# A change to a kernel

A Trainium2 kernel in raw Bass. Each change is traced through the code before it is run; then its result is given, and at the end why.

## The inputs

From the reference program:

~~~python
D_MODEL = 2048
BATCH = 1
SEQ = 512
DEPTH = 1
MIX_WIDTH = D_MODEL
ATTN_WIDTH = D_MODEL // 2
CONV_WIDTH = MIX_WIDTH - ATTN_WIDTH
DIFF_HEAD_DIM = 64
N_DIFF_HEADS = ATTN_WIDTH // (2 * DIFF_HEAD_DIM)
DIFF_V_DIM = 2 * DIFF_HEAD_DIM
Q_BLOCK = 128
CONV_K = 3
IN_COLS = 3 * ATTN_WIDTH + 3 * CONV_WIDTH
PEER_HEADS = 8
PEER_N_KEYS = 128
PEER_N_EXPERTS = PEER_N_KEYS * PEER_N_KEYS
PEER_QUERY_DIM = 256
PEER_HALF = PEER_QUERY_DIM // 2
PEER_TOPK = 16
TOKEN_BLOCK = 128
EPS = 1e-6
kernel_name = "hymba_diffattn_shortconv_peer"
_drawn_inputs = setup_inputs
def setup_inputs(seed: int = 0) -> dict:
    key = jax.random.key(seed)
    ks = jax.random.split(key, 17)
    def nrm(k, shape, scale):
        return jax.random.normal(k, shape, jnp.float32) * scale
    return {
        "x": nrm(ks[0], (BATCH, SEQ, D_MODEL), 1.0),
        "attn_norm_g": 1.0 + nrm(ks[1], (DEPTH, D_MODEL), 0.02),
        "w_in": nrm(ks[2], (DEPTH, D_MODEL, IN_COLS), D_MODEL ** -0.5),
        "q_norm_g": 1.0 + nrm(ks[3], (DEPTH, DIFF_HEAD_DIM), 0.02),
        "k_norm_g": 1.0 + nrm(ks[4], (DEPTH, DIFF_HEAD_DIM), 0.02),
        "lambda_q1": nrm(ks[5], (DEPTH, DIFF_HEAD_DIM), 0.1),
        "lambda_k1": nrm(ks[6], (DEPTH, DIFF_HEAD_DIM), 0.1),
        "lambda_q2": nrm(ks[7], (DEPTH, DIFF_HEAD_DIM), 0.1),
        "lambda_k2": nrm(ks[8], (DEPTH, DIFF_HEAD_DIM), 0.1),
        "subln_g": 1.0 + nrm(ks[9], (DEPTH, DIFF_V_DIM), 0.02),
        "conv_w": nrm(ks[10], (DEPTH, CONV_K, CONV_WIDTH), CONV_K ** -0.5),
        "w_out": nrm(ks[11], (DEPTH, MIX_WIDTH, D_MODEL), MIX_WIDTH ** -0.5),
        "ffn_norm_g": 1.0 + nrm(ks[12], (DEPTH, D_MODEL), 0.02),
        "peer_w_q": nrm(ks[13], (DEPTH, D_MODEL, PEER_HEADS * PEER_QUERY_DIM), D_MODEL ** -0.5),
        "peer_subkeys": nrm(ks[14], (DEPTH, PEER_HEADS, 2, PEER_N_KEYS, PEER_HALF), PEER_HALF ** -0.5),
        "peer_u": nrm(ks[15], (DEPTH, PEER_N_EXPERTS, D_MODEL), D_MODEL ** -0.5),
        "peer_v": nrm(ks[16], (DEPTH, PEER_N_EXPERTS, D_MODEL), 0.5),
    }
def setup_inputs(seed=0):
    import zlib
    import numpy as np
    out = dict(_drawn_inputs(seed))
    spreads = {}
    factors = {'k_norm_g': 3.005, 'lambda_q1': 156.227, 'subln_g': 2.811, 'ffn_norm_g': 2.93}
    for name, (base, spread) in spreads.items():
        noise = np.random.default_rng([zlib.crc32(name.encode()), seed]).standard_normal(out[name].shape)
        drawn = base * np.exp(spread * noise) if base else spread * noise
        out[name] = __import__('jax').numpy.asarray(drawn.astype(out[name].dtype))
    for name, factor in factors.items():
        out[name] = (out[name] * factor).astype(out[name].dtype)
    return out
~~~

## The kernel

This version passes the check below. Parts that the changes do not touch are left out, as marked.

~~~python
from contextlib import ExitStack
import math
import concourse.bass as bass
from concourse import mybir
F32 = mybir.dt.float32
F32R = mybir.dt.float32r
U32 = mybir.dt.uint32
ALU = mybir.AluOpType
ACT = mybir.ActivationFunctionType
AX = mybir.AxisListType
P = 128
SEQ = 512
D = 2048
KT = D // P
# ... lines 15 to 22 left out
CHUNK = 512
PEER_HEADS = 8
N_KEYS = 128
N_EXPERTS = N_KEYS * N_KEYS
HALF = 128
TOPK = 16
SWEPT = SEQ - P
SWEPT_BLOCKS = TB - 1
TILES = N_EXPERTS // P
QUARTER = KT // 4
# ... lines 33 to 38 left out
RING = 8
# ... lines 40 to 42 left out
PAIRS = TILES // 2
GROUP = 4
GROUP_RING = 2
FIRST_ADDED = 7
LATE_AHEAD = RING // 2
# ... lines 48 to 54 left out
MOVED = [TILES - 4 + n - EXTRA_TILES[(n + 1) * (HEADS - 1) - 1] for n in range(len(EXTRA_AT))]
# ... lines 56 to 85 left out
assert TILES == PEER_HEADS * TOPK
# ... lines 87 to 114 left out
class Steps:
# ... lines 116 to 126 left out
    def leave(self, trips):
        assert self.n - self.first == self.per, f"{self.n - self.first} steps, not {self.per}"
        self.base = self.outside + (trips - 1) * self.per
def decoder_layer(nc, x, attn_norm_g, w_in, q_norm_g, k_norm_g, lambda_q1, lambda_k1, lambda_q2, lambda_k2,
                  subln_g, conv_w, w_out, ffn_norm_g, peer_w_q, peer_subkeys, peer_u, peer_v, out):
    ctx = ExitStack()
    with ctx:
# ... lines 134 to 152 left out
        hT_hi = at("hT_hi", 0, [P, KT, SEQ], F32R)
        hT_lo = at("hT_lo", 32, [P, KT, SEQ], F32R)
        mix_hi, mix_lo, h2T_hi = hT_hi, hT_lo, hT_hi
# ... lines 156 to 169 left out
        wi_lo = [at(f"wi_lo{i}", 112 + 8 * i, [P, QUARTER, CHUNK], F32R) for i in range(2)]
# ... lines 171 to 173 left out
        wo_lo = [at(f"wo_lo{i}", kb, [P, QUARTER, CHUNK], F32R) for i, kb in enumerate((96, 176))]
# ... lines 175 to 184 left out
        w_hi = [at(f"w_hi{i}", 144 + 8 * i, [P, QUARTER, CHUNK], F32R) for i in range(2)]
        w_raw = [at(f"w_raw{i}", 160 + 8 * i, [P, QUARTER, CHUNK]) for i in range(2)]
# ... lines 187 to 197 left out
        v_ring = [at(f"v_ring{i}", 8 * i if i < 4 else 112 + 8 * i, [P, D]) for i in range(RING)]
# ... lines 199 to 224 left out
        wo0_hi = nc.alloc_sbuf_tensor_at("wo0_hi", [P, QUARTER, CHUNK], F32R, offset=late)
        wo0_lo = nc.alloc_sbuf_tensor_at("wo0_lo", [P, QUARTER, CHUNK], F32R, offset=late + 8 * KB)
# ... lines 227 to 260 left out
        pair = sb("pair", [P, 2, TOPK], U32)
# ... lines 262 to 280 left out
        def v_raw(h, b):
            return v_one[:, :] if isinstance(h, int) and h == 0 and b < 2 else v_two[b // 2 % 2][:, b % 2, :]
        def pair_of(pair, first):
            half = pair % (GROUP // 2)
            return grid_rows[pair // (GROUP // 2) % GROUP_RING][:, 2 * half:2 * half + 2, first:first + GRID]
        def products_of(pair):
            return pair_of(pair, 0)
        def gates_of(pair):
            return pair_of(pair, GRID)
        products_one = nc.dram_tensor("products_one", (N_EXPERTS * P, 1), F32, kind="Internal").ap()
        products_one_v = products_one.rearrange("(e t) o -> e (t o)", t=P)
        grid = nc.dram_tensor("grid", (N_EXPERTS * ROW, 1), F32, kind="Internal").ap()
        grid_v = grid.rearrange("(e t) o -> e (t o)", t=ROW)
        uT_all = nc.dram_tensor("uT_all", (TURNED * P, D), F32, kind="Internal").ap()
        mix_all = nc.dram_tensor("mix_all", (KT, P, SEQ), F32, kind="Internal").ap()
        x_mid = nc.dram_tensor("x_mid", (SWEPT_BLOCKS, P, D), F32, kind="Internal").ap()
        ps = ctx.enter_context(nc.psum_tensor("ps", [P, 8, CHUNK], F32))
        def turned_bank(n, t, b):
            return ps[:, b if (n, t) == (1, 1) else 4 + b, :]
        ps_dense = [ps[:, TB * i:TB * i + TB, :].rearrange("p b n -> p (b n)") for i in range(DENSE)]
        ps_pq = ps[:, 6, :]
        ps_early = {(0, 0): ps[:, 0, :], (0, 1): ps[:, 1, :], (1, 0): ps[:, 2, :], (1, 1): ps[:, 5, :]}
        ps_keysT = ps[:, 7, 0:2 * P].rearrange("p (c n) -> p c n", c=2)
        ps_key_scores = [ps[:, 7 - c, :].rearrange("p (t n) -> p t n", t=TB) for c in range(2)]
        uT_rows = [u_tile[b][:, :].rearrange("p (a k e) -> p k a e", a=QUADS, e=QUAD) for b in range(2)]
        ps_uT = [ps[:, 2 * i:2 * i + 2, :].rearrange("p b (k e) -> p (b k) e", k=4) for i in range(2)]
        const_step = sem("const_step")
        x_in = sems("x_in", TB)
        gain_in = sem("gain_in")
        vec_in = sem("vec_in")
        vec_turned = sem("vec_turned")
        lam_step = sem("lam_step")
        ssq_ready = sem("ssq_ready")
        mean_ready = sem("mean_ready")
        rstd_ready = sem("rstd_ready")
        h_ready = sem("h_ready")
        hT_ps = sem("hT_ps")
        hT_hi_ready = sem("hT_hi_ready")
        hT_ready = sem("hT_ready")
# ... lines 320 to 323 left out
        proj_done = sems("proj_done", TB)
        proj_kept = sems("proj_kept", TB)
# ... lines 326 to 393 left out
        v_in = sems("v_in", RING)
# ... lines 395 to 401 left out
        group_in = sems("group_in", GROUP_RING)
        weights_ready = sem("weights_ready")
# ... lines 404 to 413 left out
            return 2 * k + 1, k
        def odd_of_head(j, m):
            k = NEAR_HEADS + 2 * j + m
            return 2 * k + 1, k
        def extra(j, n):
            return TOPK * j + EXTRA_AT[n] + (j + 2) // 8 * MOVED[n], ODD_TURNED + n * (HEADS - 1) + j
        def store_turned(engine, pair, row, stored):
            rows = uT_all[bass.ds(row * P, P), :].rearrange("(r d) (a m) -> a d r m", r=QUADS, a=QUADS)
            for a in range(QUADS):
                engine.dma_start(rows[a], seg_turned[pair][QUAD * a:QUAD * (a + 1), :, :, :].rearrange("d r k e -> d r (k e)"))\
                    .then_inc(stored, 16)
        def half_place(j, i):
            place = extra(j, i // 2 - 2) if i >= 4 else odd_of_head(j, 1 + i // 2)
            return place, i % 2
        def half_of_head(i):
            return HALF_PLACES[i][0]
        def halves_turned(j, i):
            return 4 * (NEAR_HEADS + 1) + 2 * (HALVES_A_HEAD * j + i)
        @nc_block.sync
        def _(sp):
            def load_quarter(weights, c, q, order):
                rows = slice(QUARTER * order[q], QUARTER * (order[q] + 1))
                sp.dma_start(w_raw[q % 2][:, :, :],
                             weights[:, rows, bass.ds(c * CHUNK, CHUNK)])\
                    .then_inc(w_in_raw[q % 2], 16)
            def load_rows(pair, tile):
                sp.dma_start(seg_rows[pair][:, :], u_table[bass.ds(tile * P, P), :]).then_inc(seg_in[pair], 16)
            def load_half(x, tile, half):
                cols = slice(half * D // HALVES, (half + 1) * D // HALVES)
                sp.dma_start(half_rows[x][:, :], u_table[bass.ds(tile * P, P), cols]).then_inc(half_in[x], 16)
            def next_half(j, i):
                (tile, _), half = half_place(j, i)
                sp.wait_ge(seg_ready[NEAR], halves_turned(j, i) - 2 * TURNED_SINCE[i])
                load_half(half_of_head(i), tile, half)
            def keep_turned(pair, n, place, then=None):
                sp.wait_ge(seg_ready[pair], 4 * n + 4)
# ... lines 450 to 513 left out
            for t in range(TB):
# ... lines 515 to 517 left out
                elif t == 1:
# ... lines 519 to 535 left out
            for t in range(TB):
                sp.wait_ge(proj_done[t], QKV_CHUNKS)
# ... lines 538 to 546 left out
            def load_mix(q):
                sp.dma_start(mixT[:, QUARTER * q:QUARTER * (q + 1), :],
                             mix_all[QUARTER * q:QUARTER * (q + 1)].rearrange("k p t -> p k t")).then_inc(mix_in[q], 16)
            sp.wait_ge(o_stored, 16 * QUARTER)
            sp.wait_ge(qk_normed, 2 * HEADS)
            sp.wait_ge(av_done[1], 2 * (HEADS - 1))
            sp.dma_start(wo_raw0, w_out_v[:, 0:QUARTER, 0:CHUNK]).then_inc(w_in_raw[0], 16)
            sp.dma_start(mix0_raw, mix_all[0:QUARTER].rearrange("k p t -> p k t")).then_inc(mix_in[0], 16)
            sp.wait_ge(w_ready, 4 * QKV_CHUNKS + 1)
            sp.dma_start(wo_raw0, w_out_v[:, QUARTER * MIX_ORDER[1]:QUARTER * (MIX_ORDER[1] + 1), 0:CHUNK])\
# ... lines 557 to 595 left out
            def load_group(i, group):
                rows = bass.ds(group * GROUP * P, GROUP * P)
                sp.dma_start(grid_rows[i][:, :, :].rearrange("p j t -> p (j t)"),
                             grid_v[rows, :].rearrange("(p j) t -> p (j t)", j=GROUP)).then_inc(group_in[i], 16)
            def sweep(i, choosing, last_head=False):
                for b in range(TOPK):
# ... lines 602 to 604 left out
                    elif last >= 0:
# ... lines 606 to 635 left out
            for b in range(2):
                sp.wait_ge(uT_half1_ps[b], turned_by_pe(b, TILES))
            load_two(0, 1)
            for b in range(2):
                sp.wait_ge(u_used[b], TILES // 2)
            load_group(1, 1)
            sp.dma_start(x_one[:, :], x_mid[0]).then_inc(x_in[1], 16)
            for b in range(2):
                sp.wait_ge(swept_stored[b], 32 * TILES // 2)
            def dense(h, first=False, last=False):
                for b in range(TOPK):
                    group = TOPK // GROUP * h + b // GROUP
                    if b % 2 == 1 and not (last and b + GROUP >= TOPK):
                        sp.wait_ge(v_lo_ready, TOPK * h + b + 1)
                        if first and b == 1:
                            for n in range(2):
                                sp.wait_ge(v0_used[n], TILES // 2)
                        load_two(group + 1, b // 2 % 2)
                    if b % GROUP == 1 and not (last and b // GROUP + GROUP_RING >= TOPK // GROUP):
                        sp.wait_ge(a_lo_ready, TOPK // 2 * h + b // 2 + 2)
                        load_group(b // GROUP % GROUP_RING, group + GROUP_RING)
# ... lines 657 to 660 left out
            sp.wait_ge(v0_used[0], TILES // 2)
            sp.wait_ge(v0_used[1], TILES // 2)
# ... lines 663 to 665 left out
            sp.wait_ge(v_used, TILES)
# ... lines 667 to 674 left out
        def _(pool):
# ... lines 676 to 768 left out
            for i in range(PEER_HEADS):
                pool.wait_ge(chosen, TB * i + 1)
                for b in range(TOPK):
                    c = TOPK * i + b
                    gather_u0(c)
                    if 0 < c <= SUMS_CAUGHT_UP:
                        gather_v0(c - 1)
                    if c >= SUMS_CAUGHT_UP:
                        gather_v0(c)
                    if c == 1:
                        for n in range(14, ZERO_DMAS):
                            zero_cells(n)
                    for h, n in scatters_beside(c):
                        if n == 0:
                            pool.wait_ge(gates_ready, 3 * h + 3)
                            pool.wait_ge(grid_done, 16 * (ZERO_DMAS + h * DENSE * TOPK))
                            pool.sem_inc(past_wait, 1)
                        d, col = n % DENSE, h * TOPK + n // DENSE
                        pool.indirect_dma_start(
                            out=grid,
                            out_offset=bass.IndirectOffsetOnAxis(ap=grid_cells[:, d, col:col + 1], axis=0),
                            in_=gates[:, 2 + d, col:col + 1], in_offset=None, compute_op=ALU.add)\
                            .then_inc(grid_done, 16)
            def fetch_product(h, s):
                col = h * TOPK + s
                pool.indirect_dma_start(
                    out=dots[:, s:s + 1], out_offset=None, in_=products_one,
                    in_offset=bass.IndirectOffsetOnAxis(ap=cells[:, col:col + 1], axis=0))\
                    .then_inc(cells_in, 16)
            def gather_v(h, s):
                c = h * TOPK + s
                ahead = RING if c < TILES - RING else LATE_AHEAD
                if c >= RING:
                    pool.wait_ge(v_used, c - ahead + 1)
                    pool.sem_inc(past_wait, 1)
                pool.indirect_dma_start(out=v_ring[s % RING][:, :], out_offset=None, in_=v_table,
                                        in_offset=slot(1, h, s)).then_inc(v_in[s % RING], 16)
            for b in range(2):
                pool.wait_ge(swept[b], TILES // 2)
            for s in range(2):
                gather_v(0, s)
            pool.wait_ge(chosen, TB * PEER_HEADS + 1)
            for b in range(2):
                pool.wait_ge(swept_stored[b], 32 * TILES // 2)
            for s in range(TOPK):
                fetch_product(0, s)
            for s in range(2, RING):
                gather_v(0, s)
            for h in range(PEER_HEADS):
                if h < PEER_HEADS - 1:
                    pool.wait_ge(acts_ready, h + 1)
                for s in range(RING, TOPK):
                    gather_v(h, s)
                    if h < PEER_HEADS - 1:
                        fetch_product(h + 1, 2 * (s - RING))
                        fetch_product(h + 1, 2 * (s - RING) + 1)
                if h < PEER_HEADS - 1:
                    for s in range(RING):
                        gather_v(h + 1, s)
        @nc_block.scalar
        def _(act):
            def square(n, t):
                if n == 0:
                    act.wait_ge(x_in[t], 16)
                else:
                    act.wait_ge(out_added[t], OUT_CHUNKS)
                nc.scalar.activation(h_rows[:, t, :], x_rows[:, t, :], ACT.Square,
                                     accum_out=ssq[:, n * TB + t:n * TB + t + 1]).then_inc(ssq_ready, 1)
            def high(n, t):
                act.wait_ge(hT_ps, n * TB + t + 1)
                for b in range(4):
                    nc.scalar.activation(hT_hi[:, 4 * b:4 * b + 4, t * P:(t + 1) * P],
                                         turned_bank(n, t, b).rearrange("p (k t) -> p k t", k=4),
                                         ACT.Copy).then_inc(hT_hi_ready, 1)
            def split_weights(c, q, before, done):
                n = c + before
                act.wait_ge(w_in_raw[q % 2], 16 * (2 * n + q // 2 + 1))
                if isinstance(c, int) and (c, before) == (0, QKV_CHUNKS) and q < 2:
                    for x in (LEFT, RIGHT):
                        act.wait_ge(half_kept[x], 16 * QUADS * (HALF_STORES[x] + HALF_USES[x]))
                    nc.scalar.activation((wo0_hi if q == 0 else w_hi[1])[:, :, :], wo_raw0, ACT.Copy).then_inc(w_hi_ready, 1)
                    return
                act.wait_ge(*((w_used[q - 2], n + 1) if q >= 2 else (w_used[2], n) if q == 0 else (done[TB - 1], c)))
                nc.scalar.activation(w_hi[q % 2][:, :, :], w_raw[q % 2][:, :, :], ACT.Copy).then_inc(w_hi_ready, 1)
            def split_wi(c, q):
                split_weights(c, q, 0, proj_done)
            def keep_qkv(c):
                for t in (0, 2):
                    act.wait_ge(proj_done[t], c + 1)
                    nc.scalar.activation(qkv[:, t, bass.ds(c * CHUNK, CHUNK)], ps[:, t, :], ACT.Copy)\
                        .then_inc(proj_kept[t], 1)
            def split_wc(j, p):
                act.wait_ge(wc_in[p % 2], 16 * (PIECES // 2 * j + p // 2 + 1))
                before_j, before = (j, p - PIECE_RING) if p >= PIECE_RING else (j - 1, p + PIECE_RING)
                if not (isinstance(before_j, int) and before_j < 0):
                    act.wait_ge(*((wc_half_used, PIECES // 2 * before_j + before // 2 + 1) if before % 2 == 0
                                  else (conv_done[before // 2], before_j + 1)))
                nc.scalar.activation(wc_hi[:, p % PIECE_RING, :, :], wc_raw[p % 2][:, :, :], ACT.Copy)\
                    .then_inc(wc_hi_ready, 1)
            chunks = QKV_CHUNKS
            square(0, 0)
            square(0, 1)
            high(0, 0)
            split_wi(0, 0)
            square(0, 2)
            high(0, 1)
            square(0, 3)
            split_wi(0, 1)
            high(0, 2)
            high(0, 3)
            act.wait_ge(lam_step, 1)
            nc.scalar.activation(lam[:, 2:4], lam[:, 0:2], ACT.Exp).then_inc(lam_step, 1)
            with act.Fori(0, chunks - 1) as c:
                split_wi(c, 2)
                split_wi(c, 3)
                split_wi(c + 1, 0)
                keep_qkv(c)
                split_wi(c + 1, 1)
            split_wi(chunks - 1, 2)
            split_wi(chunks - 1, 3)
            act.wait_ge(seg_stored[FAR], 16 * QUADS * FAR_QKV)
            for p in range(PIECE_RING - 1):
# ... lines 891 to 896 left out
            def split_mix(q):
# ... lines 898 to 901 left out
                nc.scalar.activation(mix_hi[:, QUARTER * q:QUARTER * (q + 1), :],
                                     mixT[:, QUARTER * q:QUARTER * (q + 1), :], ACT.Copy).then_inc(mix_hi_ready, 1)
            def mix_o(j):
                act.wait_ge(oT_ps, j + 1)
                nc.scalar.activation(o_mix, ps[:, 6, :], ACT.Copy, scale=vec[:, V_SUB:V_SUB + 1]).then_inc(o_out, 1)
            def head(j, first, last):
# ... lines 908 to 913 left out
                def keep_aT(qb):
                    act.wait_ge(a_turned[qb % 2], 2 * j + qb // 2 + 1)
                    act.wait_ge(av_done[qb % 2], 2 * j + qb // 2)
                    nc.scalar.activation(aT[:, qb % 2, 0:(qb + 1) * P], ps[:, 6, 0:(qb + 1) * P], ACT.Copy)\
# ... lines 918 to 921 left out
                for i in range(2):
                    act.wait_ge(qkT_ps, 2 * j + i + 1)
                    nc.scalar.activation(qkT[:, i, :], ps[:, 6 + i, :], ACT.Copy,
# ... lines 925 to 933 left out
                nc.scalar.activation(c_sb, ps[:, 1, :], ACT.Copy).then_inc(cb_kept, 1)
# ... lines 935 to 945 left out
                nc.scalar.activation(b_sb, ps[:, 0, :], ACT.Copy).then_inc(cb_kept, 1)
# ... lines 947 to 954 left out
                nc.scalar.activation(o_sq, ps[:, 7, :], ACT.Square).then_inc(o_squared, 1)
# ... lines 956 to 968 left out
            nc.scalar.activation(mix_hi[:, 0:QUARTER, :], mix0_hi.bitcast(F32), ACT.Copy).then_inc(mix0_kept, 1)
            nc.scalar.activation(mix_lo[:, 0:QUARTER, :], mix0_lo.bitcast(F32), ACT.Copy).then_inc(mix0_kept, 1)
# ... lines 971 to 990 left out
            def split_wq(h, c, early=False):
# ... lines 992 to 994 left out
                elif (h, c) == (1, 1):
# ... lines 996 to 1004 left out
            high(1, 0)
            high(1, 1)
            square(1, 3)
            for t in range(2, TB):
                high(1, t)
# ... lines 1010 to 1060 left out
            def sweep(i, querying, choosing, last=False):
                for b in range(TOPK):
# ... lines 1063 to 1085 left out
                    nc.scalar.activation(products[b % 2][:, :], ps[:, 4 + b % 2, 0:SWEPT], ACT.Gelu)\
# ... lines 1087 to 1106 left out
            def split_v(h, b, c):
                if isinstance(h, int) and h == 0 and b < 2:
                    act.wait_ge(v_one_in, 16 * (b + 1))
                elif b // 2 % 2 == 0:
# ... lines 1111 to 1114 left out
            def split_pair(pair, i):
                act.wait_ge(weights_ready, pair + 1)
                nc.scalar.activation(a_hi[i % 2][:, :, :], products_of(i), ACT.Copy).then_inc(a_hi_ready, 1)
# ... lines 1118 to 1125 left out
            def dense(h, first, last):
                for b in range(TOPK):
                    pair = TOPK // 2 * h + b // 2
                    ahead = not (last and b >= TOPK - 2)
                    if not (first and b == 0):
                        if first and b == 1:
                            for n in range(2):
                                act.wait_ge(swept[n], TILES // 2)
# ... lines 1134 to 1136 left out
                    if first and b == 2:
                        act.wait_ge(u_used[1], TILES // 2)
                        split_pair(1, 1)
                        gelu0(TILES - 1)
# ... lines 1141 to 1147 left out
        def _(dve):
            v = nc.vector
            steps = Steps(dve, dve_step)
            link, done = steps.link, steps.done
            def past():
                dve.sem_inc(past_wait, 1)
            def mean(n, t):
                i = n * TB + t
                dve.wait_ge(ssq_ready, i + 1)
                v.tensor_scalar(rstd[:, i:i + 1], ssq[:, i:i + 1], 1.0 / D, EPS, ALU.mult, ALU.add)\
                    .then_inc(mean_ready, 1)
            def scale(n, t):
                i = n * TB + t
                dve.wait_ge(rstd_ready, n * HEAD_MEANS + i + 1)
                if t == 0:
                    dve.wait_ge(gain_in, 16 * (n + 1))
                v.scalar_tensor_tensor(out=h_rows[:, t, :], in0=x_rows[:, t, :], scalar=rstd[:, i:i + 1],
                                       in1=gains[n], op0=ALU.mult, op1=ALU.mult).then_inc(h_ready, 1)
            def low(n, t):
                i = n * TB + t
                dve.wait_ge(hT_ps, i + 1)
                for b in range(4):
                    bank = turned_bank(n, t, b).rearrange("p (k t) -> p k t", k=4)
                    part = slice(4 * b, 4 * b + 4), slice(t * P, (t + 1) * P)
                    target = hT_lo if n == 0 else h2T_lo
                    dve.wait_ge(hT_hi_ready, 4 * i + b + 1)
                    v.tensor_tensor(target[:, *part], bank, hT_hi[:, *part].bitcast(F32), ALU.subtract)\
                        .then_inc(hT_ready, 1)
            def split_weights(c, q, before, w_lo):
                dve.wait_ge(w_hi_ready, 4 * (c + before) + q + 1)
                v.tensor_tensor(w_lo[q % 2][:, :, :], w_raw[q % 2][:, :, :], w_hi[q % 2][:, :, :].bitcast(F32),
                                ALU.subtract).then_inc(w_ready, 1)
            def split_wi(c, q):
                split_weights(c, q, 0, wi_lo)
            def keep_qkv(c):
                for t in (1, 3):
                    dve.wait_ge(proj_done[t], c + 1)
                    v.tensor_copy(qkv[:, t, bass.ds(c * CHUNK, CHUNK)], ps[:, t, :]).then_inc(proj_kept[t], 1)
            def split_wc(j, p):
                dve.wait_ge(wc_hi_ready, PIECES * j + p + 1)
                v.tensor_tensor(wc_lo[:, p % PIECE_RING, :, :], wc_raw[p % 2][:, :, :],
                                wc_hi[:, p % PIECE_RING, :, :].bitcast(F32), ALU.subtract).then_inc(wc_ready, 1)
            chunks = QKV_CHUNKS
            mean(0, 0)
            scale(0, 0)
            mean(0, 1)
            scale(0, 1)
            low(0, 0)
            split_wi(0, 0)
            mean(0, 2)
            scale(0, 2)
            low(0, 1)
            mean(0, 3)
            split_wi(0, 1)
            scale(0, 3)
            low(0, 2)
            low(0, 3)
            def turn_rows(pair, n, stage, parts=range(4)):
                if parts[0] == 0:
                    if stage == "qkv":
                        loads, stores = n, n
                    elif pair == NEAR:
                        loads, stores = n - NEAR_OUT + HALF_LOADS[LEFT] + HALF_USES[LEFT], n - KEPT_BY_POOL
                    else:
                        loads, stores = n + 1 + HALF_USES[RIGHT], n
                    dve.wait_ge(seg_in[pair], 16 * loads + 16)
# ... lines 1214 to 1236 left out
            for i in range(2):
                link(v.tensor_tensor(lam_prod[:, :], lam_in[:, 2 * i, :], lam_in[:, 2 * i + 1, :], ALU.mult))
# ... lines 1239 to 1244 left out
            link(v.tensor_copy(vec[:, :], ps[:, 4, 0:N_VEC]))
            link(v.tensor_scalar(vec[:, V_Q:V_Q + 1], vec[:, V_Q:V_Q + 1], HD ** -0.5, None, ALU.mult))
            v.tensor_scalar(vec[:, V_SUB:V_SUB + 1], vec[:, V_SUB:V_SUB + 1], 1.0 - LAM_INIT, None, ALU.mult)\
# ... lines 1248 to 1273 left out
            def split_wo(c, q):
# ... lines 1275 to 1277 left out
                high, low_part = ((wo0_hi, wo0_lo), (w_hi[1], wo_lo[1]))[q]
                dve.wait_ge(w_hi_ready, 4 * QKV_CHUNKS + q + 1)
                v.tensor_tensor(low_part[:, :, :], wo_raw0, high[:, :, :].bitcast(F32), ALU.subtract).then_inc(w_ready, 1)
            def split_mix(q):
# ... lines 1282 to 1285 left out
                part = slice(QUARTER * q, QUARTER * (q + 1))
                v.tensor_tensor(mix_lo[:, part, :], mixT[:, part, :], mix_hi[:, part, :].bitcast(F32), ALU.subtract)\
                    .then_inc(mix_ready, 1)
            def norm_qk(j, part):
                rows = [qkv[:, :, bass.ds(i * ATTN + j * P, P)] for i in range(2)]
                if part == 1:
# ... lines 1292 to 1294 left out
                    for i in range(2):
                        v.tensor_tensor(qk_n[:, i, :].rearrange("p (t c d) -> p t c d", t=TB, c=2),
                                        rows[i].rearrange("p t (c d) -> p t c d", c=2),
                                        qk_ss[:, 8 * i:8 * i + 8].rearrange("p (t c) -> p t c", c=2).unsqueeze(3)
                                        .to_broadcast([P, TB, 2, HD]), ALU.mult).then_inc(qk_normed, 1)
                    return
                done(v.tensor_tensor(sq[:, 0, :].rearrange("p (t n) -> p t n", t=TB), rows[0], rows[0], ALU.mult))
                link(v.tensor_tensor(sq[:, 1, :].rearrange("p (t n) -> p t n", t=TB), rows[1], rows[1], ALU.mult))
                link(v.reduce_sum(qk_ss[:, :], sq[:, :, :].rearrange("p a (g d) -> p (a g) d", d=HD), axis=AX.X))
                v.tensor_scalar(qk_ss[:, :], qk_ss[:, :], 1.0 / HD, EPS, ALU.mult, ALU.add).then_inc(mean_ready, 1)
            for t in range(TB):
                dve.wait_ge(proj_kept[t], chunks)
# ... lines 1307 to 1314 left out
            def head(j, last):
                split_wc(j, 3)
                done(v.tensor_scalar(alibi[:, :], alibi[:, :], 0.5, None, ALU.mult))
# ... lines 1318 to 1321 left out
                def biased(qb):
# ... lines 1323 to 1326 left out
                    for c in range(2):
                        v.tensor_tensor_reduce(out=probs[:, qb % 2, c, 0:n], in0=ps[:, 2 + 2 * (qb % 2) + c, 0:n],
# ... lines 1329 to 1332 left out
                    v.tensor_scalar(neg_max[:, qb % 2, :], row_max[:, qb % 2, :], -1.0, None, ALU.mult)\
                        .then_inc(max_ready, 1)
                def combined(qb):
# ... lines 1336 to 1338 left out
                    link(v.tensor_tensor(inv_sum[:, i, 1:2], inv_sum[:, i, 1:2], neg_lam[:, :], ALU.mult))
                    link(v.tensor_scalar(probs[:, i, 1, 0:n], probs[:, i, 1, 0:n], inv_sum[:, i, 1:2], None, ALU.mult))
                    past()
                    v.scalar_tensor_tensor(out=probs[:, i, 0, 0:n], in0=probs[:, i, 0, 0:n],
                                           scalar=inv_sum[:, i, 0:1], in1=probs[:, i, 1, 0:n],
                                           op0=ALU.mult, op1=ALU.add).then_inc(a_ready, 1)
# ... lines 1345 to 1371 left out
                v.tensor_scalar(o_ss[:, :], o_ss[:, :], 1.0 / VD, EPS, ALU.mult, ALU.add).then_inc(mean_ready, 1)
# ... lines 1373 to 1376 left out
                v.tensor_tensor(o_n.rearrange("p (t n) -> p t n", t=TB),
                                ps[:, 7, :].rearrange("p (t n) -> p t n", t=TB),
                                o_ss[:, :].unsqueeze(2).to_broadcast([P, TB, VD]), ALU.mult).then_inc(o_normed, 1)
# ... lines 1380 to 1388 left out
                v.tensor_tensor(conv_u, ps[:, 1, :], c_sb, ALU.mult).then_inc(conv_step, 1)
                dve.wait_ge(conv_step, 2 * j + 1)
                link(v.tensor_scalar(conv_y, conv_u, conv_taps[:, 2, :], None, ALU.mult))
                for lag in (1, 2):
                    past()
                    link(v.scalar_tensor_tensor(out=conv_y[:, lag:], in0=conv_u[:, 0:SEQ - lag],
                                                scalar=conv_taps[:, 2 - lag, :], in1=conv_y[:, lag:],
                                                op0=ALU.mult, op1=ALU.add))
                dve.wait_ge(cb_kept, 2 * j + 2)
                v.tensor_tensor(b_sb, conv_y, b_sb, ALU.mult).then_inc(conv_step, 1)
                dve.wait_ge(conv_step, 2 * j + 2)
            with dve.Fori(0, HEADS - 1) as j:
                steps.enter(j, 21)
                head(j, last=False)
                steps.leave(HEADS - 1)
            head(HEADS - 1, last=True)
            def add_mixed(c, t):
# ... lines 1406 to 1408 left out
                v.tensor_tensor(part, ps[:, t, :], part, ALU.add).then_inc(out_added[t], 1)
# ... lines 1410 to 1436 left out
            def split_wq(h, c, first=0, end=4, early=False):
                if first == 0:
                    dve.wait_ge(wq_hi_ready, 2 * h + c + 1)
                raw, high, low_part = wq_early[h, c] if early else (w_peer, wq_hi, wq_lo)
                part = slice(4 * first, 4 * end)
                v.tensor_tensor(low_part[:, part, :], raw[:, part, :], high[:, part, :].bitcast(F32), ALU.subtract)\
# ... lines 1443 to 1454 left out
            low(1, 0)
            low(1, 1)
            mean(1, 3)
            scale(1, 3)
            low(1, 2)
            low(1, 3)
# ... lines 1461 to 1476 left out
            def choose_pairs(t, part, first=None):
                if part == 0:
                    tops, index = (half_top[:, 0, :], half_idx[:, 0, :]) if first is None else first
                    v.tensor_scalar(half_num[:, 0, :], index, float(N_KEYS), None, ALU.mult)\
# ... lines 1481 to 1486 left out
                else:
                    next8(top[:, t, :], top_idx, cand_rest[:, :])
                    v.tensor_scalar(neg_top[:, t:t + 1], top[:, t, 0:1], -1.0, None, ALU.mult).then_inc(top_ready, 1)
            def choose_experts(unit, t, cols, part):
# ... lines 1491 to 1498 left out
                else:
                    dve.wait_ge(key_scores_read, unit + 1)
                    link(v.tensor_tensor(pick[:, :, :, :], pick[:, :, :, :],
                                         half_num[:, :, :].unsqueeze(2).to_broadcast([P, 2, TOPK, TOPK]), ALU.mult))
# ... lines 1503 to 1506 left out
            def choose(h, slot, part):
# ... lines 1508 to 1512 left out
                elif slot % 4 == 2:
# ... lines 1514 to 1516 left out
            def choose_gates(h):
# ... lines 1518 to 1520 left out
                v.tensor_tensor(gates[:, :, cols], gate_exps[:, :, :],
                                gate_inv[:, :].unsqueeze(2).to_broadcast([P, TB, TOPK]), ALU.mult)\
                    .then_inc(gates_ready, 1)
                dve.wait_ge(chosen, TB * h + TB)
                for d in range(DENSE):
                    v.tensor_scalar(grid_cells[:, d, cols], experts[:, 2 + d, cols], float(ROW),
                                    token_col[:, 2 + d:3 + d], ALU.mult, ALU.add).then_inc(gates_ready, 1)
# ... lines 1528 to 1562 left out
            def dot(c):
                b = c % TOPK
                dve.wait_ge(u_in[c % 2], 16 * (c // 2 + 1))
                v.tensor_tensor_reduce(out=u_row[c % 2][:, :], in0=u_row[c % 2][:, :], in1=h_rows[:, 0, :],
                                       scale=1.0, scalar=0.0, op0=ALU.mult, op1=ALU.add,
                                       accum_out=dots0[:, b:b + 1]).then_inc(u_used[c % 2], 1)
            def add(c):
# ... lines 1570 to 1573 left out
                v.scalar_tensor_tensor(out=x_rows[:, 0, :], in0=v_row[c % 2][:, :], scalar=acts0[:, b:b + 1],
                                       in1=x_rows[:, 0, :], op0=ALU.mult, op1=ALU.add)\
                    .then_inc(v0_used[c % 2], 1)
                dve.wait_ge(v0_used[c % 2], c // 2 + 1)
            def sweep(i, querying, choosing, last=False):
                for b in range(TOPK):
# ... lines 1580 to 1590 left out
                    if last and b == TOPK - 1:
                        weigh_pair(1)
                    elif c > 1 and not split_first:
                        split_u(c + 1, 0)
                    if last and b == TOPK - 2:
                        weigh_pair(0)
# ... lines 1597 to 1616 left out
                    if last and b == 0:
                        dve.wait_ge(chosen, TB * PEER_HEADS)
                        v.tensor_scalar(cells[:, :], experts[:, 1, :], float(P),
                                        token_col[:, 0:1], ALU.mult, ALU.add).then_inc(chosen, 1)
# ... lines 1621 to 1626 left out
            def weigh_pair(pair):
                dve.wait_ge(group_in[pair // 2 % GROUP_RING], 16 * (pair // 2 // GROUP_RING + 1))
                v.tensor_tensor(products_of(pair), products_of(pair), gates_of(pair), ALU.mult)\
                    .then_inc(weights_ready, 1)
            def rest_pair(pair):
                dve.wait_ge(a_hi_ready, pair + 1)
                v.tensor_tensor(a_lo[pair % 2][:, :, :], products_of(pair), a_hi[pair % 2][:, :, :].bitcast(F32),
# ... lines 1634 to 1649 left out
            def weigh(h):
                dve.wait_ge(cells_in, 16 * TOPK * (h + 1))
                if h > 0:
                    dve.wait_ge(v_used, TOPK * h)
                    past()
                v.tensor_tensor(acts[:, :], dots[:, :], gates[:, 1, h * TOPK:(h + 1) * TOPK], ALU.mult)\
                    .then_inc(acts_ready, 1)
                dve.wait_ge(acts_ready, h + 1)
            def accumulate(c):
                h, s = c // TOPK, c % TOPK
                if c == 0:
                    dve.wait_ge(x_in[1], 48)
                if s == 0:
                    weigh(h)
                dve.wait_ge(v_in[s % RING], 16 * (2 * h + s // RING + 1))
                if c > 0:
                    past()
                    dve.wait_ge(v_used, c)
                past()
                v.scalar_tensor_tensor(out=x_one[:, :], in0=v_ring[s % RING][:, :], scalar=acts[:, s:s + 1],
                                       in1=x_one[:, :], op0=ALU.mult, op1=ALU.add).then_inc(v_used, 1)
            def added(tile):
                return min(TILES, max(0, (tile - FIRST_ADDED) * TILES // (TILES - 1 - FIRST_ADDED)))
            def dense():
                rest_v(1, 1)
                dot(TILES - 1)
                rest_v(2, 2)
                rest_pair(1)
                add(TILES - 1)
                weigh_pair(2)
                for tile in range(3, TILES):
                    pair, b = tile // 2, tile % TOPK
                    rest_v(tile, b)
                    if tile < TILES - 2 and b % 2 == 0:
                        weigh_pair(pair + 1)
                    if tile < TILES - 2 and b % 2 == 1:
                        rest_pair(pair + 1)
                    for c in range(added(tile), added(tile + 1)):
                        accumulate(c)
            dense()
            for d in range(DENSE):
                dve.wait_ge(x_in[2 + d], 48)
                for m in range(TB):
                    cols = slice(m * CHUNK, (m + 1) * CHUNK)
                    dve.wait_ge(dense_done, TB * d + m + 1)
                    v.tensor_tensor(x_end[d][:, cols], ps_dense[d][:, cols], x_end[d][:, cols], ALU.add)\
                        .then_inc(x_end_ready, 1)
        @nc_block.tensor
        def _(pe):
            mm, turn = nc.tensor.matmul, nc.tensor.transpose
            def turn_rows(n, t):
                pe.wait_ge(h_ready, n * TB + t + 1)
                for b in range(4):
                    if (n, t) == (1, 1):
                        pe.wait_ge(out_added[b], OUT_CHUNKS)
                    elif t > 0:
                        pe.wait_ge(hT_ready, 4 * (n * TB + (0 if (n, t) == (1, 2) else t - 1)) + b + 1)
                    for k in range(4 * b, 4 * b + 4):
                        last = turn(turned_bank(n, t, b)[:, (k % 4) * P:(k % 4 + 1) * P],
                                    h_rows[:, t, k * P:(k + 1) * P], ident[:, :])
                last.then_inc(hT_ps, 1)
            def split_products(out, a_hi, a_lo, b_hi, b_lo, first, last):
                mm(out, a_hi, b_hi, start=first, stop=False)
                mm(out, a_lo, b_hi, start=False, stop=False)
                return mm(out, a_hi, b_lo, start=False, stop=last)
            def quarter_of(c, q, t, order, w_lo, source_hi, source_lo, finished, kept):
                if q == 0 and not (isinstance(c, int) and c == 0):
                    pe.wait_ge(kept[t], c)
                tokens = slice(t * P, (t + 1) * P)
                for k in range(QUARTER):
                    last = split_products(
                        ps[:, t, :], source_hi[:, QUARTER * order[q] + k, tokens],
                        source_lo[:, QUARTER * order[q] + k, tokens], w_hi[q % 2][:, k, :], w_lo[q % 2][:, k, :],
                        q == 0 and k == 0, q == 3 and k == QUARTER - 1)
                if q == 3:
                    last.then_inc(finished[t], 1)
                elif t == TB - 1:
                    last.then_inc(w_used[q], 1)
            def qkv_quarter(c, q, t):
                quarter_of(c, q, t, range(4), wi_lo, hT_hi, hT_lo, proj_done, proj_kept)
            def out_quarter(c, q, t):
                quarter_of(c, q, t, MIX_ORDER, wo_lo, mix_hi, mix_lo, out_done, out_added)
            pe.wait_ge(const_step, 8)
            turn_rows(0, 0)
            turn_rows(0, 1)
            pe.wait_ge(w_ready, 1)
            pe.wait_ge(hT_ready, 4)
            qkv_quarter(0, 0, 0)
            turn_rows(0, 2)
            pe.wait_ge(hT_ready, 8)
            qkv_quarter(0, 0, 1)
            pe.wait_ge(w_ready, 2)
            qkv_quarter(0, 1, 0)
            turn_rows(0, 3)
            qkv_quarter(0, 1, 1)
            pe.wait_ge(hT_ready, 12)
            qkv_quarter(0, 0, 2)
            pe.wait_ge(hT_ready, 4 * TB)
            qkv_quarter(0, 0, 3)
            pe.wait_ge(vec_in, 16 * 10)
            turn(ps[:, 4, 0:N_VEC], vec_rows[:, :], ident[0:N_VEC, 0:N_VEC]).then_inc(vec_turned, 1)
            qkv_quarter(0, 1, 2)
            qkv_quarter(0, 1, 3)
            for q in range(2, 4):
                pe.wait_ge(w_ready, q + 1)
                for t in range(TB):
                    qkv_quarter(0, q, t)
            with pe.Fori(1, QKV_CHUNKS) as c:
                for q in range(4):
                    pe.wait_ge(w_ready, 4 * c + q + 1)
                    for t in range(TB):
                        qkv_quarter(c, q, t)
            pe.wait_ge(proj_kept[0], QKV_CHUNKS)
            pe.wait_ge(vec_turned, 2)
            def turn_o(j):
                pe.wait_ge(o_normed, j + 1)
                for t in range(TB):
                    last = turn(ps[:, 6, t * P:(t + 1) * P], o_n[:, t * P:(t + 1) * P], ident[:, :])
                last.then_inc(oT_ps, 1)
            def head(j, first):
                def conv(s, bank, k0, k1):
                    for k in range(k0, k1):
# ... lines 1772 to 1775 left out
                        last = split_products(ps[:, bank, :], wc_hi[:, ring, k % HALF_KT, :],
                                              wc_lo[:, ring, k % HALF_KT, :], hT_hi[:, k, :], hT_lo[:, k, :],
# ... lines 1778 to 1782 left out
                def scores(qb):
                    pe.wait_ge(scores_read[qb % 2], 4 * j + 2 * (qb // 2))
                    for c in range(2):
                        last = mm(ps[:, 2 + 2 * (qb % 2) + c, 0:(qb + 1) * P],
# ... lines 1787 to 1789 left out
                def turn_a(qb):
                    pe.wait_ge(a_ready, TB * j + qb + 1)
                    pe.wait_ge(aT_ready, TB * j + qb)
                    for kb in range(qb + 1):
                        last = turn(ps[:, 6, kb * P:(kb + 1) * P], probs[:, qb % 2, 0, kb * P:(kb + 1) * P],
                                    ident[:, :])
                    last.then_inc(a_turned[qb % 2], 1)
                def apply_v(qb):
                    pe.wait_ge(aT_ready, TB * j + qb + 1)
                    for kb in range(qb + 1):
                        last = mm(ps[:, 7, qb * P:(qb + 1) * P], aT[:, qb % 2, kb * P:(kb + 1) * P],
# ... lines 1801 to 1809 left out
                for i in range(2):
# ... lines 1811 to 1813 left out
                    for t in range(TB):
                        last = turn(ps[:, 6 + i, t * P:(t + 1) * P], qk_n[:, i, t * P:(t + 1) * P], ident[:, :])
                    last.then_inc(qkT_ps, 1)
                if first:
                    for t in range(1, TB):
                        pe.wait_ge(proj_kept[t], QKV_CHUNKS)
# ... lines 1820 to 1845 left out
            def first_quarter(t):
                for k in range(QUARTER):
                    last = split_products(ps[:, t, :], mix0_hi[:, k, t * P:(t + 1) * P], mix0_lo[:, k, t * P:(t + 1) * P],
# ... lines 1849 to 1884 left out
            def queries(h, c, quarter, into=ps_pq, high=wq_hi, low=wq_lo):
# ... lines 1886 to 1888 left out
                for k in range(4 * quarter, 4 * quarter + 4):
                    last = split_products(into, high[:, k, :], low[:, k, :], h2T_hi[:, k, :], h2T_lo[:, k, :],
# ... lines 1891 to 1908 left out
            def first_queries(tokens, quarter, ready, last=False):
                pe.wait_ge(hT_ready, ready)
# ... lines 1911 to 1932 left out
            def sweep(i, querying, last=False):
                for b in range(TOPK):
# ... lines 1935 to 1937 left out
                    for half in range(2):
# ... lines 1939 to 1941 left out
                        for k in range(8):
                            summed = split_products(ps[:, 4 + b % 2, 0:SWEPT], uT_hi[half][:, k, :],
# ... lines 1944 to 1950 left out
                        elif more and half == 0:
# ... lines 1952 to 1982 left out
            def dense(h, first, last):
                for b in range(TOPK):
# ... lines 1985 to 1987 left out
                    for d in range(DENSE):
                        for m in range(D // CHUNK):
# ... lines 1990 to 1992 left out
                            added = split_products(ps[:, TB * d + m, :], a_hi[i][:, b % 2, tokens],
# ... lines 1994 to 1996 left out
                            if last and b == TOPK - 1:
                                added.then_inc(dense_done, 1)
                    if not (last and b == TOPK - 1):
                        added.then_inc(v_tile_used, 1)
            for b in range(2):
                pe.wait_ge(swept_kept[b], TILES // 2)
# ... lines 2003 to 2023 left out
~~~

## The check

Each version is built for the chip and then run in the instruction-level simulator with its race detector on. The run must end, and the outputs must be finite and agree with the reference within bounds. A version can fail by a data race, a semaphore race, a deadlock, NaN or inf, wrong values, a read of memory that it has not written, or a refusal by the build. The simulator fills memory that was never written with NaN and refuses most reads of bytes that still belong to an earlier tile. The race detector takes semaphore waits and drains, with what follows from them, as order. Queue order serves between TensorE's matmuls and transposes, except in the row-tile case below; on another engine it does not order a compute instruction's write after an earlier compute instruction's read, whatever the distance. It also counts as data races, when nothing orders them, two engines on one PSUM bank and 32-partition quadrant, reads included; two matmuls from different row tiles of one tiling mode into one bank and quadrant; and two Pool instructions in which different Q7 cores both read or both write the same 16 partitions, the cores being counted from each operand's start partition. A wait on an engine's compute instruction covers its earlier compute instructions. Most reads of SBUF or PSUM bytes last written under another tensor's name are refused, padding included.

## Change 1, to the kernel above

~~~diff
--- before.py
+++ after.py
@@ -429,6 +429,8 @@
             return HALF_PLACES[i][0]
         def halves_turned(j, i):
             return 4 * (NEAR_HEADS + 1) + 2 * (HALVES_A_HEAD * j + i)
+        def added(tile):
+            return min(TILES, max(0, (tile - FIRST_ADDED) * TILES // (TILES - 1 - FIRST_ADDED)))
         @nc_block.sync
         def _(sp):
             def load_quarter(weights, c, q, order):
@@ -789,6 +791,17 @@
                             out_offset=bass.IndirectOffsetOnAxis(ap=grid_cells[:, d, col:col + 1], axis=0),
                             in_=gates[:, 2 + d, col:col + 1], in_offset=None, compute_op=ALU.add)\
                             .then_inc(grid_done, 16)
+            def weigh_pair(pair):
+                pool.wait_ge(group_in[pair // 2 % GROUP_RING], 16 * (pair // 2 // GROUP_RING + 1))
+                nc.gpsimd.tensor_tensor(products_of(pair), products_of(pair), gates_of(pair), ALU.mult)\
+                    .then_inc(weights_ready, 1)
+            weighed = [3]
+            def weigh_ahead(c):
+                sums = c - RING + 1
+                tile = next(n for n in range(FIRST_ADDED, TILES) if added(n + 1) >= sums)
+                while weighed[0] < PAIRS and weighed[0] <= tile // 2 + 1:
+                    weigh_pair(weighed[0])
+                    weighed[0] += 1
             def fetch_product(h, s):
                 col = h * TOPK + s
                 pool.indirect_dma_start(
@@ -799,6 +812,7 @@
                 c = h * TOPK + s
                 ahead = RING if c < TILES - RING else LATE_AHEAD
                 if c >= RING:
+                    weigh_ahead(c)
                     pool.wait_ge(v_used, c - ahead + 1)
                     pool.sem_inc(past_wait, 1)
                 pool.indirect_dma_start(out=v_ring[s % RING][:, :], out_offset=None, in_=v_table,
@@ -815,6 +829,7 @@
             for s in range(2, RING):
                 gather_v(0, s)
             for h in range(PEER_HEADS):
+                weigh_ahead(TOPK * h + RING)
                 if h < PEER_HEADS - 1:
                     pool.wait_ge(acts_ready, h + 1)
                 for s in range(RING, TOPK):
@@ -1668,8 +1683,6 @@
                 past()
                 v.scalar_tensor_tensor(out=x_one[:, :], in0=v_ring[s % RING][:, :], scalar=acts[:, s:s + 1],
                                        in1=x_one[:, :], op0=ALU.mult, op1=ALU.add).then_inc(v_used, 1)
-            def added(tile):
-                return min(TILES, max(0, (tile - FIRST_ADDED) * TILES // (TILES - 1 - FIRST_ADDED)))
             def dense():
                 rest_v(1, 1)
                 dot(TILES - 1)
@@ -1680,8 +1693,6 @@
                 for tile in range(3, TILES):
                     pair, b = tile // 2, tile % TOPK
                     rest_v(tile, b)
-                    if tile < TILES - 2 and b % 2 == 0:
-                        weigh_pair(pair + 1)
                     if tile < TILES - 2 and b % 2 == 1:
                         rest_pair(pair + 1)
                     for c in range(added(tile), added(tile + 1)):
~~~

### Trace

1. Hunks in order.
 - `added(tile)` moves from the DVE block to the shared scope; its body is unchanged.
 - Pool gains `weigh_pair`, which waits on `group_in`, multiplies in place in `grid_rows`, and increments `weights_ready`. It also gains `weighed = [3]` and `weigh_ahead(c)`.
 - `gather_v` calls `weigh_ahead(c)` before its `v_used` wait when `c >= RING`.
 - The Pool head loop calls `weigh_ahead(TOPK * h + RING)` before the `acts_ready` wait.
 - DVE loses its own `added`.
 - DVE `dense` loses `weigh_pair(pair + 1)` on even tiles. Its `weigh_pair` for pairs 0, 1 and 2 stays.

2. Which pairs moved? The removed line ran at tiles 4, 6, ..., 124 and weighed pairs 3 to 63. Pool starts at 3 and is bounded by `PAIRS` = 64, so the set is the same if the last calls reach 63. For c = 127, sums = 120. `added(n + 1) >= 120` needs (n - 6) * 128 // 120 >= 120, so n - 6 = 113 and n = 119, which allows pairs up to 119 // 2 + 1 = 60. Pairs 61 to 63 are therefore never weighed by any call, since c = 127 is the largest argument. DVE still calls `rest_pair(61)` at tile 121, because 121 < 126 and it is odd. That call waits `a_hi_ready` 62, and `split_pair` increments that only after `weights_ready` reaches 62. Only 0..60 are weighed, so the count stops at 61. This alone leaves DVE waiting for ever.

3. Does the run get even that far? `gather_v` uses `ahead = RING if c < TILES - RING else LATE_AHEAD`, so c = 120 waits `v_used` >= 120 - 4 + 1 = 117. `weigh_ahead(120)` has sums = 113. The least k with k * 128 // 120 >= 113 is 106 (113.07), so n + 1 = 113 and tile = 112, and pairs run up to 57. The head-loop call for h = 7 also passes 16 * 7 + 8 = 120, so it adds nothing more.

4. DVE at the end of that stretch:
 - Tile 113: `rest_pair(57)`, then accumulations 113 up to `added(114)` = 107 * 128 // 120 = 114.
 - Tile 114: accumulations up to `added(115)` = 108 * 128 // 120 = 115, so `v_used` = 115.
 - Tile 115: `rest_v(115, 3)`, then `rest_pair(58)` comes before its accumulations.

 `rest_pair(58)` waits `a_hi_ready` >= 59. ACT's `split_pair` for pair 58 waits `weights_ready` >= 59, and 58 increments exist (pairs 0 to 57). Pool is the only writer left, and it is at `v_used` >= 117 with the value at 115. DVE waits on ACT, ACT on Pool, Pool on DVE. No queue can move, whatever the schedule.

5. Could the earlier trips block? First trip: c = 8 gives sums 1, `added(8)` = 128 // 120 = 1, tile 7, pairs 3 and 4. Pair 3 needs `group_in[1]` >= 16 from `load_group(1, 1)`. Pair 4 needs `group_in[0]` >= 32 from `load_group(0, 2)`, which waits `a_lo_ready` 2, that is `rest_pair(1)`, early in DVE `dense`. Neither needs a sum, so both arrive. Middle trip: c = 64, sums 57, k = 54 (57.6), tile 60, pairs up to 31. The wait is `v_used` >= 57, and sum 57 is made at tile 60. Up to that tile DVE asks at most `rest_pair(30)` at tile 59. With RING ahead the lookahead is enough; the mismatch begins only where `LATE_AHEAD` takes over.

6. Is `weights_ready` still ordered with two engines incrementing it? Pair 2 on DVE and pair 3 on Pool both wait `group_in[1]` >= 16. DVE reaches `weigh_pair(2)` after `rest_v(2, 2)`, `rest_pair(1)` and `add(TILES - 1)`. Pool's preceding printed waits are `swept`, `chosen` and `swept_stored`, and none follows DVE's pair 2. ACT's wait for count 3 can then be met by Pool's pair 3 while pair 2 is unweighed. That is a semaphore race, and ACT's read of `products_of(2)` would be unordered with DVE's write. It stands as a second fault, dependent on which engine gets there first.

7. Are Pool's operands legal? `tensor_tensor` takes fp32 SBUF slices of `grid_rows` with the same partitions for inputs and output, and no PSUM, which the Trainium skill's GPSIMD page forbids to that engine. Each Q7 core stays on its own 16 partitions. Consecutive calls touch different pairs, and no Pool call reads another core's output. The bytes were loaded under the `grid_rows` name behind `group_in`. Legal.

8. Is reloading `grid_rows` still safe? `load_group(i, group + 2)` waits `a_lo_ready`, whose `rest_pair` follows ACT's split of that pair, which for Pool-weighed pairs is meant to follow Pool's write through `weights_ready`. Once the counts of steps 3 and 6 are set aside, that chain covers the reload.

9. Weighing. Two independent starvations exist: the cycle at gather 120, and the missing pairs 61 to 63. The first is met on every schedule, with `weights_ready` at 58, `v_used` at 115 and Pool wanting 117. The two-engine increment of `weights_ready` comes earlier in time and might be reported first as a semaphore race, but it depends on timing, while the cycle does not. The forecast is a hang, with the semaphore race as the main alternative.

Verdict before the run: it deadlocks (chance of passing: 2 in 100).

### Result

The version failed with a semaphore race.

~~~text
SemaphoreRace: Pool (I-4126) increments semaphore 248:weights_ready from 3 to 4 and is not ordered after Activation (I-7630)'s wait for it >= 3, which can be met by DVE (I-12246) (incremented it to 3) and also by this update: on hardware the wait may pass after either.
~~~

## Trying a fix

Step 6 found it: DVE's pair 2 makes `weights_ready` 3, and Pool's pair 3, I-4126, is ordered after neither that increment nor Activation's wait. Pool must first wait for 3. Steps 2 and 3 hold too: the lookahead must follow `LATE_AHEAD`, and pairs 61 to 63 need weighing.

~~~diff
--- before.py
+++ after.py
@@ -797,6 +797,5 @@
                     .then_inc(weights_ready, 1)
             weighed = [3]
-            def weigh_ahead(c):
-                sums = c - RING + 1
+            def weigh_ahead(sums):
                 tile = next(n for n in range(FIRST_ADDED, TILES) if added(n + 1) >= sums)
                 while weighed[0] < PAIRS and weighed[0] <= tile // 2 + 1:
@@ -813,5 +812,5 @@
                 ahead = RING if c < TILES - RING else LATE_AHEAD
                 if c >= RING:
-                    weigh_ahead(c)
+                    weigh_ahead(c - ahead + 1)
                     pool.wait_ge(v_used, c - ahead + 1)
                     pool.sem_inc(past_wait, 1)
@@ -829,6 +828,7 @@
             for s in range(2, RING):
                 gather_v(0, s)
+            pool.wait_ge(weights_ready, 3)
             for h in range(PEER_HEADS):
-                weigh_ahead(TOPK * h + RING)
+                weigh_ahead(TOPK * h + 1)
                 if h < PEER_HEADS - 1:
                     pool.wait_ge(acts_ready, h + 1)
@@ -841,4 +841,5 @@
                     for s in range(RING):
                         gather_v(h + 1, s)
+            weigh_ahead(TILES)
         @nc_block.scalar
         def _(act):
~~~

Pool's increments now follow DVE's three. Gather 120 waits for 117 sums, made at tile 116, after pairs up to 59 are weighed; gather 127 waits for 124 after pair 62, and the last call reaches 63. Each group load needs only earlier tiles, whose gathers are already issued. Pool's new wait needs no further gather. The remaining risk is Activation's partly left-out order and the Pool arithmetic, the latter not yet run this far. Chance of passing: 84 in 100.

The patched version passed the check.

The pass confirms that the patch's edits suffice together; the patched version was not run on a chip. The patch cures the race and keeps pairs 3 to 63 on Pool. It gives up the overlap of DVE's pair 2 with Pool's pair 3, which the count requires. The wait, the count taken from `ahead` and the last call were not tested alone, so no run proved the starvation of steps 2 and 3.

## Why change 1 failed

An increment that a `>=` wait did not count is safe when it is ordered after that wait, or after the increments that the wait counted. Before the change one engine made every increment in pair order, which gave the second of these.

A chip could be harmed too: the Trainium skill's architecture page says engines run in parallel and synchronize only through semaphores, so ACT could copy pair 2's products before the multiplication by the gates.

The trace in hindsight. Step 6 found the reported race, but its closing words, "dependent on which engine gets there first", already hold the mistake that step 9 builds on. Step 9 ranked it wrongly: "it depends on timing, while the cycle does not". It was assumed that the detector reports only when Pool really arrives first. The stated check takes waits as order, so missing order is enough, and here DVE did arrive first. The race lies near the start of `dense`; the cycle lies at gather 120.

Step 6 also did not say why counts 1 and 2 are safe: `load_group(1, 1)` follows `u_used`, which places Pool's pair 3 after DVE's pairs 0 and 1.

The recount supports the starvation of steps 2 to 4, but no run showed it. In the patched version the lookahead takes the same count that the gather then waits for, `c - ahead + 1`, so the pairs that DVE needs to reach that count stand earlier in Pool's queue. The call `weigh_ahead(TILES)` weighs what is left.

To carry over. When part of a loop that increments a counted semaphore, waited for with `>=`, moves to another engine, check at the handover that the new engine's first increment is ordered after the old engine's last one, or after every wait that the old engine's increments are meant to meet. A race reported from missing order comes ahead of a later hang, even if the run's timing happens to be right.
